# Weight-split granularity parameter, and recorded handles for the stage-one stores and second modulation loads

A Trainium2 kernel in Tile, reviewed for correctness before it was run.

## The reference

~~~python
import math
import jax, jax.numpy as jnp
from jax import lax
import numpy as np
D_MODEL = 1024
BATCH = 1
SEQ = 1024
DEPTH = 1
DEC_BATCH = 1
DEC_SEQ = 1024
PAST_LEN = 128
D_MIX = D_MODEL
MLA_HEADS = 4
NOPE_DIM = 128
ROPE_DIM = 64
V_DIM = 128
QK_DIM = NOPE_DIM + ROPE_DIM
Q_LORA = 256
KV_LORA = 128
ROPE_THETA = 10000.0
Q_BLOCK = 128
MLA_WIDTH = MLA_HEADS * V_DIM
FOURIER_WIDTH = D_MIX - MLA_WIDTH
F_GROUPS = 8
F_GROUP_DIM = FOURIER_WIDTH // F_GROUPS
D_IN = Q_LORA + KV_LORA + ROPE_DIM + FOURIER_WIDTH
D_FF = int(math.ceil(8 * D_MODEL / 3 / 256) * 256)
N_MOD = 6
EPS = 1e-6
kernel_name = "hybrid_mla_fnet_adaln_encoder"
def rmsnorm(x, g):
    xf = x.astype(jnp.float32)
    y = xf * lax.rsqrt(jnp.mean(xf * xf, axis=-1, keepdims=True) + EPS)
    return (y * g.astype(jnp.float32)).astype(x.dtype)
def rope_tables(seq):
    pos = jnp.arange(seq, dtype=jnp.float32)
    inv = 1.0 / (ROPE_THETA ** (jnp.arange(0, ROPE_DIM, 2, dtype=jnp.float32) / ROPE_DIM))
    ang = pos[:, None] * inv[None, :]
    return jnp.cos(ang), jnp.sin(ang)
def apply_rope(x, cos, sin):
    half = ROPE_DIM // 2
    xf = x.astype(jnp.float32)
    x1, x2 = xf[..., :half], xf[..., half:]
    out = jnp.concatenate([x1 * cos - x2 * sin, x2 * cos + x1 * sin], axis=-1)
    return out.astype(x.dtype)
def mla_group(q_lat, kv_lat, k_pe, g_q_lat, w_uq, g_kv_lat, w_ukv):
    b, s, _ = q_lat.shape
    cos, sin = rope_tables(s)
    q = (rmsnorm(q_lat, g_q_lat) @ w_uq).reshape(b, s, MLA_HEADS, QK_DIM)
    q_nope, q_pe = q[..., :NOPE_DIM], q[..., NOPE_DIM:]
    q_pe = apply_rope(q_pe, cos[:, None, :], sin[:, None, :])
    kv = (rmsnorm(kv_lat, g_kv_lat) @ w_ukv).reshape(b, s, MLA_HEADS, NOPE_DIM + V_DIM)
    k_nope, v = kv[..., :NOPE_DIM], kv[..., NOPE_DIM:]
    k_pe = apply_rope(k_pe, cos, sin)
    scale = 1.0 / math.sqrt(QK_DIM)
    nb = s // Q_BLOCK
    qn = q_nope.reshape(b, nb, Q_BLOCK, MLA_HEADS, NOPE_DIM).transpose(1, 0, 2, 3, 4)
    qp = q_pe.reshape(b, nb, Q_BLOCK, MLA_HEADS, ROPE_DIM).transpose(1, 0, 2, 3, 4)
    def attend(args):
        qn_b, qp_b = args
        sc = (jnp.einsum('bqhd,bkhd->bhqk', qn_b, k_nope)
              + jnp.einsum('bqhr,bkr->bhqk', qp_b, k_pe)).astype(jnp.float32) * scale
        p = jax.nn.softmax(sc, axis=-1).astype(v.dtype)
        return jnp.einsum('bhqk,bkhd->bqhd', p, v)
    o = lax.map(attend, (qn, qp))
    return o.transpose(1, 0, 2, 3, 4).reshape(b, s, MLA_WIDTH)
def fourier_group(f_in, w_four):
    b, s, _ = f_in.shape
    f = f_in.reshape(b, s, F_GROUPS, F_GROUP_DIM).astype(jnp.float32)
    fr = jnp.real(jnp.fft.fft2(f, axes=(1, 3), norm='ortho')).astype(f_in.dtype)
    out = jnp.einsum('bsgc,gcd->bsgd', fr, w_four)
    return out.reshape(b, s, FOURIER_WIDTH)
def layer(x, c, w_ada, b_ada, g_mix, w_in, g_q_lat, w_uq, g_kv_lat, w_ukv, w_four,
          w_out, g_ffn, w_gate, w_up, w_down):
    mod = jax.nn.silu(c) @ w_ada + b_ada
    sh1, sc1, ga1, sh2, sc2, ga2 = [m[:, None, :] for m in jnp.split(mod, N_MOD, axis=-1)]
    h = rmsnorm(x, g_mix) * (1.0 + sc1) + sh1
    z = h @ w_in
    o1 = Q_LORA
    o2 = o1 + KV_LORA
    o3 = o2 + ROPE_DIM
    q_lat, kv_lat, k_pe, f_in = z[..., :o1], z[..., o1:o2], z[..., o2:o3], z[..., o3:]
    y_mla = mla_group(q_lat, kv_lat, k_pe, g_q_lat, w_uq, g_kv_lat, w_ukv)
    y_four = fourier_group(f_in, w_four)
    mix = jnp.concatenate([y_mla, y_four], axis=-1) @ w_out
    x = x + ga1 * mix
    h2 = rmsnorm(x, g_ffn) * (1.0 + sc2) + sh2
    ffn = (jax.nn.silu(h2 @ w_gate) * (h2 @ w_up)) @ w_down
    return x + ga2 * ffn
def setup_inputs(seed: int = 0) -> dict:
    key = jax.random.key(seed)
    ks = jax.random.split(key, 24)
    f32 = jnp.float32
    def nrm(k, shape, fan_in, mult=1.0):
        return jax.random.normal(k, shape, f32) * (mult * fan_in ** -0.5)
    def gain(k, shape):
        return 1.0 + 0.05 * jax.random.normal(k, shape, f32)
    return {
        "x_prompt": jax.random.normal(ks[0], (BATCH, SEQ, D_MODEL), f32),
        "x_sample": jax.random.normal(ks[1], (DEC_BATCH, DEC_SEQ, D_MODEL), f32),
        "c_prompt": jax.random.normal(ks[2], (BATCH, D_MODEL), f32),
        "c_sample": jax.random.normal(ks[3], (DEC_BATCH, D_MODEL), f32),
        "w_ada": nrm(ks[4], (DEPTH, D_MODEL, N_MOD * D_MODEL), D_MODEL, 0.5),
        "b_ada": 0.02 * jax.random.normal(ks[5], (DEPTH, N_MOD * D_MODEL), f32),
        "g_mix": gain(ks[6], (DEPTH, D_MODEL)),
        "w_in": nrm(ks[7], (DEPTH, D_MODEL, D_IN), D_MODEL),
        "g_q_lat": gain(ks[8], (DEPTH, Q_LORA)),
        "w_uq": nrm(ks[9], (DEPTH, Q_LORA, MLA_HEADS * QK_DIM), Q_LORA),
        "g_kv_lat": gain(ks[10], (DEPTH, KV_LORA)),
        "w_ukv": nrm(ks[11], (DEPTH, KV_LORA, MLA_HEADS * (NOPE_DIM + V_DIM)), KV_LORA),
        "w_four": nrm(ks[12], (DEPTH, F_GROUPS, F_GROUP_DIM, F_GROUP_DIM), F_GROUP_DIM),
        "w_out": nrm(ks[13], (DEPTH, D_MIX, D_MODEL), D_MIX),
        "g_ffn": gain(ks[14], (DEPTH, D_MODEL)),
        "w_gate": nrm(ks[15], (DEPTH, D_MODEL, D_FF), D_MODEL),
        "w_up": nrm(ks[16], (DEPTH, D_MODEL, D_FF), D_MODEL),
        "w_down": nrm(ks[17], (DEPTH, D_FF, D_MODEL), D_FF),
        "g_final": gain(ks[18], (D_MODEL,)),
    }
def reference(x_prompt, x_sample, c_prompt, c_sample, w_ada, b_ada, g_mix, w_in, g_q_lat,
              w_uq, g_kv_lat, w_ukv, w_four, w_out, g_ffn, w_gate, w_up, w_down, g_final):
    def trunk(x, c):
        for l in range(DEPTH):
            x = layer(x, c, w_ada[l], b_ada[l], g_mix[l], w_in[l], g_q_lat[l], w_uq[l],
                      g_kv_lat[l], w_ukv[l], w_four[l], w_out[l], g_ffn[l], w_gate[l],
                      w_up[l], w_down[l])
        return rmsnorm(x, g_final)
    y_prompt = trunk(x_prompt, c_prompt)
    y_sample = trunk(x_sample, c_sample)
    return (y_prompt, y_sample)
_drawn_inputs = setup_inputs
def setup_inputs(seed=0):
    import zlib
    import numpy as np
    out = dict(_drawn_inputs(seed))
    spreads = {}
    factors = {'b_ada': 2.799,
     'g_mix': 6.41,
     'g_q_lat': 8.0,
     'w_uq': 3.144,
     'g_kv_lat': 8.0,
     'g_ffn': 3.898}
    for name, (base, spread) in spreads.items():
        noise = np.random.default_rng([zlib.crc32(name.encode()), seed]).standard_normal(out[name].shape)
        drawn = base * np.exp(spread * noise) if base else spread * noise
        out[name] = __import__('jax').numpy.asarray(drawn.astype(out[name].dtype))
    for name, factor in factors.items():
        out[name] = (out[name] * factor).astype(out[name].dtype)
    return out
~~~

## The kernel before

This version passed the check below.

Parts that the change does not touch are left out, as marked.

~~~python
import functools
import math
from contextlib import ExitStack
import numpy as np
import concourse.bass as bass
import concourse.tile as tile
from concourse import mybir
from concourse.masks import make_identity
from concourse._compat import with_exitstack
F32 = mybir.dt.float32
F32R = mybir.dt.float32r
BF16 = mybir.dt.bfloat16
AF = mybir.ActivationFunctionType
ALU = mybir.AluOpType
AX = mybir.AxisListType
PSUM = bass.MemoryType.PSUM
DRAM = bass.MemoryType.DRAM
P = 128
D = 1024
N = 1024
NC = D // P
HEADS = 4
NOPE = 128
ROPE = 64
VD = 128
QL = 256
KVL = 128
DZ = QL + KVL + ROPE
G = 8
GD = 64
NOUT = 6
VALS = 18
FF = 2816
NF = FF // P
EPS = 1e-6
SCALE = 1.0 / math.sqrt(NOPE + ROPE)
NCOS = 256
NNYQ = 24
NZC = NCOS + NNYQ
NZS = 256
NCS = NZC + NZS
NY2 = 2 * NNYQ
ZOW = 4
NTE = 258
NT = 514
NX = 2 * (NCOS + NNYQ)
@with_exitstack
def hybrid_encoder_kernel(ctx: ExitStack, tc: tile.TileContext, a: dict):
    nc = tc.nc
    here = {}
    def rd(t):
        return t.bitcast(F32)
    def split(hi, lo, src, eng=None):
        here["a"] = nc.scalar.copy(hi, src).ins
        here["v"] = (eng or nc.vector).tensor_tensor(out=lo, in0=src, in1=rd(hi), op=ALU.subtract).ins
    def first(early, late):
        tc.add_manual_dep(late, early.name, mybir.DependencyInfo(mybir.DependencyClass.NoSync, mybir.DependencyReason.DATA),
                          reason="order")
    def behind():
        st = ExitStack()
        st.enter_context(tc.issue_after(here["a"]))
        st.enter_context(tc.issue_after(here["v"]))
        return st
    def mm3(out, lh, ll, rh, rl, first, last, cont=False):
        nc.tensor.matmul(out, lh, rh, start=first, stop=False, skip_group_check=cont)
        nc.tensor.matmul(out, lh, rl, start=False, stop=False, skip_group_check=cont)
        here["t"] = here["pe"] = nc.tensor.matmul(out, ll, rh, start=False, stop=last, skip_group_check=cont).ins
    const = ctx.enter_context(tc.tile_pool(name="const", bufs=1))
    tiny = ctx.enter_context(tc.tile_pool(name="tiny", bufs=4))
    dram = ctx.enter_context(tc.tile_pool(name="dram", bufs=1, space=DRAM))
    edge = ctx.enter_context(tc.tile_pool(name="edge", bufs=1, side="right"))
    signs = edge.tile([P, 104], F32, name="edge")[:, :3]
    ident = const.tile([P, P], F32, name="ident")
    make_identity(nc, ident)
    identr = const.tile([P, P], F32R, name="identr")
    nc.vector.tensor_copy(identr, ident)
    mhalf = const.tile([P, 4], F32, name="mhalf")
    nc.gpsimd.memset(mhalf, -0.5)
    cmask = const.tile([P, 7], F32, name="cmask")
    def rstd(ms, n, rest=None):
        v = tiny.tile([P, 4], F32, name="rs_v")[:, :n]
        y = tiny.tile([P, 4], F32, name="rs_y")[:, :n]
        w = tiny.tile([P, 4], F32, name="rs_w")[:, :n]
        r = tiny.tile([P, 4], F32, name="rs_r")[:, :n]
# ... lines 85 to 94 left out
    def rstd1(ms, rest):
        v = tiny.tile([P, 4], F32, name="rs_v")[:, :1]
        y = tiny.tile([P, 4], F32, name="rs_y")[:, :1]
        w = tiny.tile([P, 4], F32, name="rs_w")[:, :1]
        r = tiny.tile([P, 4], F32, name="rs_r")[:, :1]
# ... lines 100 to 105 left out
    s1t = edge.tile([P, 2, NC], F32, name="s1")
    sh1t = const.tile([P, 2, NC], F32, name="sh1")
    s1, sh1 = ([t[:, s] for s in range(2)] for t in (s1t, sh1t))
    s2 = [const.tile([P, NC], F32, name=f"s2_{s}") for s in range(2)]
    sh2 = [const.tile([P, NC], F32, name=f"sh2_{s}") for s in range(2)]
    ga_d = dram.tile([P, 512], F32, name="ga_d")
    sc_d = dram.tile([P, NC, 32], F32, name="sc_d")
    wq_d = dram.tile([P, 2, 768], F32, name="wq_d")
    wo_d = dram.tile([P, 4, D], F32, name="wo_d")
    wm_d = [dram.tile([P, 4, D], F32, name=f"wm_d{s}") for s in range(2)]
    wn_d = dram.tile([NY2, D], F32, name="wn_d")
    hc_d = [dram.tile([P, 4, 4, 512], F32, name=f"hc_d{s}") for s in range(2)]
    lat_d = [dram.tile([P, 2, 4, N], F32, name=f"lat_d{s}") for s in range(2)]
    ckv_d = [dram.tile([P, 2, 8, KVL], F32, name=f"ckv_d{s}") for s in range(2)]
    fo_d = [dram.tile([N, D], F32, name=f"fo_d{s}") for s in range(2)]
    x2_d = [dram.tile([N, D], F32, name=f"x2_d{s}") for s in range(2)]
    s_d = [dram.tile([7, NF // 2, P, 512], F32, name=f"s_d{s}") for s in range(2)]
    t_d = dram.tile([4, NF // 2, P, 512], F32, name="t_d")
    h2_d = [dram.tile([P, NC, N], F32, name=f"h2_d{s}") for s in range(2)]
# ... lines 125 to 143 left out
    zp = zpool.enter_context(tc.tile_pool(name="zp", bufs=1, side="right", reuse_waits="tile"))
    zc = [zp.tile([P, 4, NZC], F32, name=f"zc{s}") for s in range(2)]
    zs = [zp.tile([P, 4, NZS], F32, name=f"zs{s}") for s in range(2)]
    zo = zp.tile([ZOW, NZC], F32, name="zo")
    zx = zp.tile([P, NX], F32, name="zx")
    zp.tile([P, 120], F32, name="gapz")
    nc.gpsimd.memset(zx, 0.0)
    P2 = ExitStack()
    w3 = P2.enter_context(tc.tile_pool(name="p1c", bufs=1, side="right", reuse_waits="tile"))
    with ExitStack() as st:
        p1b = st.enter_context(ExitStack())
        w2 = p1b.enter_context(tc.tile_pool(name="p1b", bufs=1, side="right", reuse_waits="tile"))
        w = st.enter_context(tc.tile_pool(name="p1", bufs=1, reuse_waits="tile"))
        pp = st.enter_context(tc.tile_pool(name="p1_ps", bufs=8, space=PSUM, reuse_waits="tile"))
        def bank():
            return pp.tile([P, 512], F32, tag="b", name="bank")
        def xtile():
            return w2.tile([P, D], F32, tag="x", name="xt", bufs=4)
        def stile(name):
            return w.tile([P, 512], F32, tag="sk", name=name, bufs=3)
        w.tile([P, 2 * D], F32, tag="hh0", name="hh0")
        wqx = w2.tile([P, 1792], F32, name="wq")
        wq = wqx[:, :1536].rearrange("p (a b) -> p a b", a=2)
        sel, dsh = wqx[:, 1536:1538], wqx[:, 1544 : 1544 + NC]
        wz_h = w.tile([P, NC, DZ], F32R, name="wz_h")
        wz_l = w.tile([P, NC, DZ], F32R, name="wz_l")
        wcs_h = w.tile([P, NC, NCS], F32R, name="wcs_h")
        wcs_l = w.tile([P, NC, NCS], F32R, name="wcs_l")
        ropec = w.tile([P, 8, ROPE], F32, name="ropec")
        ropes = w.tile([P, 8, ROPE], F32, name="ropes")
        c2 = w.tile([P, 2 * ROPE], F32, tag="t1", name="c2", bufs=2)
        lw = w.tile([P, 4, P], F32, name="lw")
        zoc = [w.tile([P, NC, ZOW], F32R, name=f"zoc{i}") for i in range(2)]
        pk = w.tile([P, 2, KVL], F32, tag="kv", name="pk", bufs=2).rearrange("p a b -> p (a b)")[:, :211]
# ... lines 178 to 182 left out
        scT = w.tile([P, NC, 32], F32, name="scT")
        nc.vector.memset(scT, 0.0)
        for tag, n, bufs in (("lq", 1024, 2), ("lq", 1024, 2), ("hl0", 2048, 1), ("gah1", 512, 1), ("hh1", 2048, 1),
                             ("eoh0", 1024, 1), ("eol0", 1024, 1), ("hl1", 2048, 1), ("gah0", 512, 1), ("sk", 512, 3),
                             ("sk", 512, 3), ("sk", 512, 3), ("eoh1", 1024, 1), ("eol1", 1024, 1), ("junk", 512, 1)):
            w.tile([P, n], F32, tag=tag, name=tag, bufs=bufs)
        wuqT = w.tile([P, HEADS, QL], F32, tag="eo", name="wuqT", bufs=1)
        mods, lq = {}, []
        def wada_tile():
            return w2.tile([P, 4, 512], F32, tag="wada", name="wada", bufs=2)
        def mod_load(c, cols, wt):
            for j, (lo_, n) in enumerate(cols):
                nj = n // 512
                nc.sync.dma_start(
                    wt[:, j * nj : (j + 1) * nj, :],
                    a["w_ada"][c * P : (c + 1) * P, lo_ : lo_ + n].rearrange("p (j n) -> p j n", n=512))
            return wt
        def mod_mm(key, c, wt):
# ... lines 201 to 238 left out
        def fold_loads():
            lq.extend(w.tile([P, 2, 512], F32, tag="lq", name="lq0", bufs=2) for _ in range(2))
# ... lines 241 to 271 left out
        def small_weights():
            w4 = w.tile([P, 4, 2, GD], F32, tag="gah0", name="w4")
# ... lines 274 to 280 left out
        def extras():
# ... lines 282 to 305 left out
            for g in range(2):
                gs = slice(512 * g, 512 * g + 512)
                ga = [w.tile([P, 512], F32, tag=f"gah{s}", name="gah") for s in range(2)]
# ... lines 309 to 328 left out
            yield
        def wz_load(i, t):
            t = t[:, : 4 * DZ].rearrange("p (a b) -> p a b", a=4)
            nc.sync.dma_start(t, a["wz"][:, i : i + 4, :])
            return t
        def wz_split(i, t):
            b = i % 4
            split(wz_h[:, i : i + 2, :], wz_l[:, i : i + 2, :], t[:, b : b + 2, :])
        def prep_mm(i, wf):
            ps = st1["wcs", i] = bank().rearrange("p (a b) -> p a b", a=4)
            for p in range(4):
                here["pe"] = nc.tensor.matmul(ps[:, p, :], wf[:, p, (i % 2) * P : (i % 2 + 1) * P], c2, start=True, stop=True).ins
        def prep_out(i):
# ... lines 342 to 354 left out
        EARLY = 7
# ... lines 356 to 361 left out
        def xt_load(k):
            s, j = pairs[k]
            st1["hf", k] = w.tile([P, NC, 2, P], F32, tag=("hh0", "hl0")[k % 2], name="xT")
            nc.sync.dma_start(st1["hf", k], a[f"xt{s}"][j].rearrange("p (c u t) -> p c u t", c=NC, u=2))
        def squares(k, ms):
            for u in range(2):
                jk = w.tile([P, D], BF16, tag="junk", name="junk", bufs=1)
                nc.scalar.activation(jk, st1["x", k][u], AF.Square, scale=1.0 / 32.0, accum_out=ms[:, u : u + 1])
        def norm(k):
            if ("x", k) not in st1:
                x_load(k)
            ms = tiny.tile([P, 2], F32, name="ms")
# ... lines 374 to 381 left out
            st1["rows", k] = lq[0].rearrange("p a b -> p (a b)") if k else w.tile([P, D], F32, tag="eo", name="xe", bufs=1), xt[0]
# ... lines 383 to 404 left out
        def eo_tiles(k):
            if k % 2 == 1:
                both = [w.tile([P, 2, NC, P], F32R, tag=f"h{t}1", name=f"eo{t}") for t in "hl"]
                return [(both[0][:, i], both[1][:, i]) for i in range(2)]
            return [tuple(w.tile([P, NC, P], F32R, tag=f"eo{t}{i}", name=f"eo{t}", bufs=1) for t in "hl") for i in range(2)]
        def flip(k, g):
            s, j = pairs[k]
            if g == 0:
                if k == 0:
                    st1["even"] = w3.tile([P, 2, NC, P], F32, tag="hf", name="hf", bufs=1)
# ... lines 415 to 425 left out
            gs = slice(2 * g, 2 * g + 2)
            split(eh[:, gs], el[:, gs], hf[:, gs])
            for c in range(2):
                cc = 2 * g + c
# ... lines 430 to 434 left out
        def evenodd(k):
# ... lines 436 to 438 left out
            for i, op in enumerate((ALU.add, ALU.subtract)):
                f = hf[:, :, 0, :] if i else w.tile([P, NC, P], F32, tag="eo", name="eo", bufs=1)
# ... lines 441 to 445 left out
                for g in range(2):
                    gs = slice(4 * g, 4 * g + 4)
                    split(fh[:, gs], fl[:, gs], f[:, gs])
                st1["eo", k].append((fh, fl))
                yield
# ... lines 451 to 468 left out
        def z_mm(k, pz, i, c):
            eh, el = st1["eo", k][i]
            mm3(pz[i][:, :DZ], eh[:, c, :], el[:, c, :], wz_h[:, c, :], wz_l[:, c, :], c == 0, c == NC - 1)
        def z_finish(k, pz):
            mz = tiny.tile([P, 4], F32, name="mz")
            if k < 2 or k == nk - 1:
                sk = [stile("lat") for _ in range(2)]
            else:
                if k == 2:
                    st1["lat"] = w3.tile([P, 4, 512], F32, tag="hf", name="lat4", bufs=1)
# ... lines 479 to 491 left out
        def z_square(pz, mz):
            jk = w.tile([P, D], BF16, tag="junk", name="junk", bufs=1)
# ... lines 494 to 496 left out
        def z_out(k, u, pz, sk, rz):
# ... lines 498 to 500 left out
            t1 = w.tile([P, 2 * ROPE], F32, tag="t1", name="t1", bufs=2)
# ... lines 502 to 513 left out
            if k + 1 < nk:
                kv = w.tile([P, 2, KVL], F32R, tag="kv", name="kv", bufs=2)
            else:
                kv = w.tile([P, 4, KVL], F32R, tag=f"gah{u}", name="kv")[:, :2, :]
            with tc.issue_after(tables[1]) if last else ExitStack():
                split(kv[:, 0, :], kv[:, 1, :], sk[:, QL : QL + KVL])
            st1.setdefault("st", []).append((ckv_d[s][:, :, ti, :], rd(kv)))
            st1["sk", k, u] = sk
            if k == 0:
                flush()
        def flush():
            for dst, t in st1.pop("st", ()):
                nc.sync.dma_start(dst, t)
        def latents(k, u):
            s, j = pairs[k]
            ti = 4 * u + j
            sk = st1.pop(("sk", k, u))
            pl = bank()
# ... lines 532 to 534 left out
            if k + 1 < nk:
                both = w.tile([P, 2, 512], F32R, tag="lq", name="lhl", bufs=2)
            else:
                if u == 0:
                    st1["lhl"] = w.tile([P, 4, 512], F32R, tag="hh0", name="lhl")
                both = st1["lhl"][:, 2 * u : 2 * u + 2, :]
            with ExitStack() as st:
                for ins in st1["tables"] if k + 2 == nk else ():
                    st.enter_context(tc.issue_after(ins))
                split(both[:, 0], both[:, 1], pl)
            st1.setdefault("st", []).append((lat_d[s][:, :, :, ti * P : ti * P + P],
                                             rd(both).rearrange("p i (a b) -> p i a b", a=4)))
            if k == 0:
# ... lines 548 to 588 left out
        def wide(tag, shape=(P, 4, 512)):
            return (w3 if tag == "hf" else w).tile(list(shape), F32, tag=tag, name="wide")
# ... lines 591 to 623 left out
        def fold_store():
            for dst, t in folded:
                nc.sync.dma_start(dst, t)
            folded.clear()
        wf_pair(0, "hh0")
# ... lines 629 to 644 left out
        with behind():
            wz_split(0, wz0)
        with tc.issue_after(here["v"]):
            row_sums(0, 1)
# ... lines 649 to 657 left out
        wuvT = w.tile([P, HEADS, KVL], F32, tag="gah1", name="wuvT")
# ... lines 659 to 667 left out
        prep_out(7)
        wz_split(2, wz0)
        then(cols_mm, 2, wt[2])
        nc.sync.dma_start(ropec, a["ropec"])
# ... lines 672 to 675 left out
        then(flip, 0, 2)
        wz_split(4, wz1)
        then(f_part, 1)
        then(cols_mm, 3, wt[3])
        x_load(2)
        wo1 = wo_load(1, wide("hl0", (P, 2, D)))
        wz_split(6, wz1)
        then(z_part, 2)
        then(cols_vecs, 3)
# ... lines 685 to 769 left out
        wr = P2.enter_context(tc.tile_pool(name="praw", bufs=1, side="right", reuse_waits="tile"))
        tb = [[None] * 2, [None] * 2]
        def raw_tile(name):
            return wr.tile([P, NT], F32, tag="raw", name=name, bufs=8)
        for _ in range(8):
            raw_tile("raw")
        zxs = [wr.tile([P, NX], F32R, name=f"zx{i}") for i in range(2)]
        zn = [wr.tile([P, 4, NY2], F32R, name=f"zn{i}") for i in range(2)]
        tcor = wr.tile([P, NTE], F32R, name="tcor")
        tb[0] = [wr.tile([P, 2, NT], F32R, name=f"tb0{i}") for i in range(2)]
# ... lines 780 to 787 left out
        def zcos_split(s, eng=None):
            z = [wr.tile([P, 4, NCOS], F32R, tag=f"z{i}", name=f"zh{i}", bufs=1) for i in range(2)]
            for c in range(0, 4, 2):
                split(z[0][:, c : c + 2], z[1][:, c : c + 2], zc[s][:, c : c + 2, :NCOS], eng)
            return z
        def nyq_split():
            for s in range(2):
                ss = slice(NNYQ * s, NNYQ * s + NNYQ)
                split(zn[0][:, :, ss], zn[1][:, :, ss], zc[s][:, :, NCOS:])
        def wn_load(s, g, wnr):
            here["wnr"] = nc.gpsimd.memset(wnr, 0.0).ins
# ... lines 799 to 805 left out
        def wm_half(s, g, h, pool, raw=None):
            if (g, h) == (0, 0):
                both = w3.tile([P, 2, 2, 512], F32R, tag="hf", name="wm00", bufs=1)
                wm = [both[:, i] for i in range(2)]
            else:
                wm = [pool.tile([P, 2, 512], F32R, tag=f"wm{i}{g}{h}", name=f"wm{i}{g}{h}", bufs=1) for i in range(2)]
            raw = wm_loads(s, g, h) if raw is None else raw
            for c in range(2):
                if h == 0:
                    split(wm[0][:, c, :], wm[1][:, c, :], raw[c])
                else:
                    nc.scalar.activation(wm[0][:, c, :], raw[c], AF.Copy, scale=cmask[:, 6:7])
# ... lines 818 to 822 left out
        wnr0 = wn_load(0, 0, raw_tile("wnr")[:, :512])
        split(zxs[0], zxs[1], zx)
        z0 = zcos_split(0)
        for c in range(2):
            split(tb[0][0][:, c, :], tb[0][1][:, c, :], raws[0, c])
        st1["tables"] = here["v"], nc.scalar.copy(tcor, cor[:, :NTE]).ins
        z = zboth(nk - 1, lambda c: flush() if c == 1 else None)
# ... lines 830 to 841 left out
    S = {}
    def add_x(i):
# ... lines 844 to 846 left out
        pc = tiny.tile([P, 1], F32, name="pc")
# ... lines 848 to 850 left out
    def half(name):
        return e.tile([P, 512], F32, tag="hv", name=name, bufs=2)
    def load_seq(s, lp=None):
        lat = [(e if s == 0 else lp).tile([P, 2, N], F32R, tag=f"lat{s}{i}", name=f"lat{s}{i}") for i in range(2)]
        ckv = [e.tile([P, 8, KVL], F32R, tag=f"ckv{i}", name=f"ckv{i}", bufs=1) for i in range(2)]
# ... lines 856 to 860 left out
    def load_q(s, b):
        ql = [e.tile([P, 2, 256], F32R, tag=f"ql{i}", name=f"ql{i}", bufs=2) for i in range(2)]
# ... lines 863 to 865 left out
    def rope_q(s, b, u, bankf):
# ... lines 867 to 880 left out
        sk = e.tile([P, HEADS, P], F32R, tag="sk", name="qsk", bufs=2)
# ... lines 882 to 884 left out
    def rope_flip(s, b, u, bankf):
# ... lines 886 to 889 left out
        qp = e.tile([P, HEADS, P], F32R, tag="qp", name="qp", bufs=4)
        nc.scalar.copy(qp, rd(pt))
        S["qp", s, b, u] = qp
    def absorb_q(s, b, h, bankf):
# ... lines 894 to 898 left out
        qa = [e.tile([P, 256], F32R, tag=f"qa{i}", name=f"qa{i}", bufs=3) for i in range(2)]
        split(qa[0], qa[1], pq[:, :256])
        S["qa", s, b, h] = qa
    def stage3_loads():
        for tag, n, bufs in (("qp", 512, 4), ("hv", 512, 2), ("sk", 512, 2), ("gah", 512, 1), ("qa0", 256, 3), ("qa1", 256, 3),
                             ("ckv0", 1024, 1), ("ckv1", 1024, 1), ("ql0", 512, 2), ("ql1", 512, 2), ("rc", 512, 1), ("rs", 512, 1)):
            e.tile([P, n], F32, tag=tag, name=tag, bufs=bufs)
        lat = [e.tile([P, 2, N], F32R, tag=f"lat0{i}", name=f"lat0{i}") for i in range(2)]
        ckv = [e.tile([P, 8, KVL], F32R, tag=f"ckv{i}", name=f"ckv{i}", bufs=1) for i in range(2)]
        ql = [e.tile([P, 2, 256], F32R, tag=f"ql{i}", name=f"ql{i}", bufs=2) for i in range(2)]
        rc = e.tile([P, 8, ROPE], F32, tag="rc", name="rc")
        rs = e.tile([P, 8, ROPE], F32, tag="rs", name="rs")
# ... lines 911 to 923 left out
    e0 = E0.enter_context(tc.tile_pool(name="p3q", bufs=1, side="left", reuse_waits="tile"))
    wq_h = e0.tile([P, 2, 768], F32R, name="wq_h")
    wq_l = e0.tile([P, 2, 768], F32R, name="wq_l")
    with ExitStack() as st:
        early = st.enter_context(ExitStack())
        wa = early.enter_context(tc.tile_pool(name="p2a", bufs=1, reuse_waits="tile"))
        w = st.enter_context(tc.tile_pool(name="p2", bufs=1, side="right", reuse_waits="tile"))
        pp = st.enter_context(tc.tile_pool(name="p2_ps", bufs=1, space=PSUM, reuse_waits="tile"))
        def bank2(tag="b"):
            return pp.tile([P, 512], F32, tag=tag, name="bank", bufs=2 if tag == "d" else 6)
        def bank2t(name, dt):
            return pp.tile([P, 4, P], dt, tag="b", name=name, bufs=6)
        for tag in "dd":
            bank2(tag)
        for _ in range(5):
            wa.tile([P, 4, 512], F32, tag="wada2", name="wada2", bufs=5)
        zh, wms, chunks = {}, {}, {}
        def mod2_load(c):
            chunks[c] = wa.tile([P, 4, 512], F32, tag="wada2", name="wada2", bufs=5)
            nc.sync.dma_start(chunks[c], a["w_ada"][c * P : (c + 1) * P, 3 * D : 3 * D + 2048].rearrange("p (j n) -> p j n", n=512))
        for c in range(3):
            mod2_load(c)
        for tag, n, bufs in (("wm010", 2, 1), ("wm110", 2, 1), ("wn1", 1, 1), ("wn0", 1, 1), ("wm001", 2, 1), ("wnh", 1, 1),
                             ("B0", 2, 1), ("B1", 2, 1), ("A0", 2, 1), ("A1", 2, 1), ("wm101", 2, 1)):
            w.tile([P, n, 512] if n > 1 else [P, 512], F32R, tag=tag, name=tag, bufs=bufs)
        for tag, n in (("wnr", 2), ("wm011", 0), ("wm111", 0), ("ea", 3), ("ed0", 3), ("ed1", 3)):
            if n:
                w.tile([P, 512], F32, tag=tag, name=tag, bufs=n)
            else:
                w.tile([P, 2, 512], F32R, tag=tag, name=tag, bufs=1)
        nyt = w.tile([P, NT], F32R, name="ny")
        w.tile([NY2, NT], F32R, tag="nyh", name="nyh", bufs=1)
        w.tile([P, 40], F32, name="gapw")
        nc.gpsimd.tensor_scalar(out=nyt, in0=ident[:, 0:1].broadcast_to([P, NT]), scalar1=0.0, scalar2=None, op0=ALU.mult).ins
        def zsplit(s, zcos=None):
            zsin = [wa.tile([P, 4, NZS], F32R, tag=f"zs{i}", name=f"zsin{i}", bufs=1) for i in range(2)]
            if zcos is None:
                zcos = zcos_split(s)
            with behind() if s == 0 else ExitStack():
                for c in range(0, 4, 2):
                    split(zsin[0][:, c : c + 2], zsin[1][:, c : c + 2], zs[s][:, c : c + 2, :])
            zh[s] = (zcos, zsin)
        def dft(s):
            z = zh.pop(s)
            A = [w.tile([P, 2, 512], F32R, tag=f"A{i}", name=f"A{i}", bufs=1) for i in range(2)]
            last = [w.tile([P, 2, 2], F32R, tag=f"An{i}", name=f"An{i}", bufs=1) for i in range(2)]
            B = [w.tile([P, 2, 512], F32R, tag=f"B{i}", name=f"B{i}", bufs=1) for i in range(2)]
# ... lines 971 to 973 left out
            for q in (0, 2, 1) if s == 0 else (0, 1):
# ... lines 975 to 986 left out
                if q == 2:
                    ah = w.tile([NY2, NT], F32R, tag="nyh", name="nyh", bufs=1)
                    al = w.tile([P, 1024], F32, tag="wm101", name="nyl", bufs=1)[:NY2, :NT]
# ... lines 990 to 994 left out
                for h, l, v in srcs:
# ... lines 996 to 998 left out
                    else:
                        split(h, l, v)
                if q == 2:
                    here["v"] = nc.vector.scalar_tensor_tensor(out=nyt[:m], in0=rd(ah), scalar=signs[:m, 0:1], in1=al,
# ... lines 1003 to 1008 left out
            for q in range(2):
                sl = slice(P * q, P * q + P)
                pb = bank2()
                for v in range(2):
                    ks = slice(256 * v, 256 * v + 256)
                    for c in range(2):
                        mm3(pb[:, ks], z[1][0][:, 2 * c + v, sl], z[1][1][:, 2 * c + v, sl],
                            tb[1][0][:, c, ks], tb[1][1][:, c, ks], c == 0, c == 1)
                split(B[0][:, q, :], B[1][:, q, :], pb)
            return A, B, nyt, last
        def prep_wn(s, g, wnr):
            wnh = w.tile([P, 512], F32R, tag="wnh", name="wnh", bufs=1)
            wn = w.tile([P, 512], F32R, tag=f"wn{g}", name=f"wn{g}", bufs=1)
# ... lines 1022 to 1027 left out
        def prep_loads(s, g):
            wnr = wn_load(s, g, w.tile([P, 512], F32, tag="wnr", name="wnr", bufs=2))
            return wnr, [wm_loads(s, g, h) for h in range(2)]
        def prep_wm(s, gs, ready=None):
            wms.setdefault(s, {})
            for g in gs:
                wnr, raw = ready or prep_loads(s, g)
                wn = wn1 if ready else prep_wn(s, g, wnr)
                with ExitStack() as st:
                    if s == 0:
                        for ins in here["ny"]:
                            st.enter_context(tc.issue_after(ins))
                    halves = [wm_half(s, g, h, w, raw[h]) for h in range(2)]
                    wms[s][g] = halves, list(wn)[-1]
        def fourier_out(s, ABn, j, g):
# ... lines 1043 to 1052 left out
            ea = w.tile([P, 512], F32, tag="ea", name="ea", bufs=3)
            nc.scalar.copy(ea, pa)
            ed = [w.tile([P, 512], F32, tag=f"ed{u}", name="ed", bufs=3) for u in range(2)]
# ... lines 1056 to 1063 left out
            for u in range(2):
                here["st"] = nc.sync.dma_start(fo_d[s][rows(j, u), gs], ed[u]).ins
        zsplit(0, z0)
        tb[1] = [wa.tile([P, 2, 512], F32R, name=f"tb1{i}") for i in range(2)]
        with behind():
            for c in range(2):
                split(tb[1][0][:, c, :], tb[1][1][:, c, :], raws[1, c][:, :512])
        mk = here["a"], here["v"]
        with behind():
            wm0 = wm_half(0, 0, 0, None, wmr0)
        scT = wa.tile([P, NC, 32], F32, name="scT2")
        nc.sync.dma_start(scT, sc_d)
        bT = wa.tile([P, 48], F32, name="bT2")
        nc.sync.dma_start(bT, a["bT"])
        gT = wa.tile([P, 2, NC], F32, name="gT2")
        nc.sync.dma_start(gT, a["gT"])
        def mod2(c):
            if c == 0:
                chunks["ps"] = bank2("d")
            wt = chunks.pop(c)
            for j in range(4):
                with tc.issue_after(here["t"]):
                    nc.tensor.matmul(chunks["ps"][32 * j : 32 * j + 32, :], scT[:, c, :], wt[:, j, :],
                                     start=(c == 0), stop=(c == NC - 1))
        wmr = prep_loads(0, 1)
# ... lines 1089 to 1096 left out
        for s in range(2):
            for t in range(8):
                with tc.issue_after(S["ld"]) if s == 1 and t == 2 else ExitStack():
                    fourier_out(s, abn, (1, 2, 3, 0)[t % 4], t // 4)
                if s == 1 and t == 1:
# ... lines 1102 to 1105 left out
                    e = E3.enter_context(tc.tile_pool(name="p3e", bufs=1, side="left", reuse_waits="tile"))
                    rc, rs = stage3_loads()
                if s == 1 and 0 < t < 5:
                    with tc.issue_after(here["st"]):
                        nc.sync.dma_start(*S["ld2"].pop(0))
                if s == 1 and t == 3:
                    load_q(0, 1)
                    ex = tiny.tile([P, 1], F32, name="ex")
# ... lines 1114 to 1124 left out
                if s == 0:
# ... lines 1126 to 1138 left out
                    if t in (4, 6):
                        c = t // 2 - 2
                        with behind(), tc.issue_after(here["ed"]):
                            split(wq_h[:, c, :], wq_l[:, c, :], rd(wq_l[:, c, :]))
            if s == 0:
                mr = wa.tile([P, 512], F32, name="modrow2")
                def last_mod():
                    mod2(NC - 2)
                    mod2(NC - 1)
                    here["mr"] = nc.scalar.copy(mr, chunks.pop("ps")).ins
                prep_wm(1, [0], wmr)
                abn = dft(1)
# ... lines 1151 to 1155 left out
    tl = tail.enter_context(tc.tile_pool(name="p4", bufs=1, side="right", reuse_waits="tile"))
    tl_ps = tail.enter_context(tc.tile_pool(name="p4_ps", bufs=1, space=PSUM, side="right", reuse_waits="tile"))
    wv = [tl.tile([P, HEADS, D], F32R, tag=f"wv{i}", name=f"wv{i}") for i in range(2)]
    def gbank():
        return tl_ps.tile([P, 512], F32, tag="g", name="gb", bufs=2)
    def tbank(name, dt=F32):
        return tl_ps.tile([P, 4, P], dt, tag="t", name=name, bufs=2)
    def out_load(s, b, u):
        r0 = (2 * b + u) * P
        x2 = tl.tile([P, D], F32, tag="x2", name="x2", bufs=2)
# ... lines 1166 to 1175 left out
    def norm2(s, b, u, pool):
# ... lines 1177 to 1179 left out
        ms = tiny.tile([P, 2], F32, name="ms2")
        xn = pool.tile([P, D], F32, tag="xn", name="xn", bufs=1)
# ... lines 1182 to 1185 left out
    def flip_h(s, b, u):
        r0 = (2 * b + u) * P
        xn = S.pop(("xn", s, b, u))
        for g in range(2):
            ht = tl.tile([P, 4, P], F32, tag="ht", name="ht", bufs=2)
# ... lines 1191 to 1208 left out
    with ExitStack() as st:
        w = st.enter_context(tc.tile_pool(name="p3", bufs=1, side="right", reuse_waits="tile"))
        pp = st.enter_context(tc.tile_pool(name="p3_ps", bufs=1, space=PSUM, reuse_waits="tile"))
        st.enter_context(E0)
        st.enter_context(E3)
        def scores(s, b, h, u):
            lat = S[s][0]
            qa, qp = S["qa", s, b, h], S["qp", s, b, u]
            us = slice(u * P, u * P + P)
            ps = pp.tile([P, N], F32, tag="s", name="ps_s", bufs=2)
# ... lines 1219 to 1226 left out
            mx = tiny.tile([P, 1], F32, name="mx")
            nb = tiny.tile([P, 1], F32, name="nb")
            sm = tiny.tile([P, 1], F32, name="sm")
            rr = tiny.tile([P, 1], F32, name="rr")
# ... lines 1231 to 1234 left out
            p = w.tile([P, N], F32, tag="p", name="p", bufs=3)
# ... lines 1236 to 1240 left out
        def flip_p(s, b, h, u):
            p = S.pop(("p", s, b, h, u))
            i = 2 * (h % 2) + u
            if i == 0:
                S["pt", s, b, h // 2] = [w.tile([P, 8, 4, P], F32R, tag=f"pt{k}", name=f"pt{k}", bufs=1) for k in range(2)]
            pth, ptl = S["pt", s, b, h // 2]
            for g in range(2):
                pt = tbank("ppt")
                for c in range(4):
                    nc.tensor.transpose(pt[:, c, :], p[:, (4 * g + c) * P : (4 * g + c + 1) * P], ident)
                split(pth[:, 4 * g : 4 * g + 4, i, :], ptl[:, 4 * g : 4 * g + 4, i, :], pt)
        def values(s, b, j):
            ckv = S[s][1]
            pth, ptl = (t.rearrange("p c i q -> p c (i q)") for t in S.pop(("pt", s, b, j)))
            if j == 0:
                S["o", s, b] = [tl.tile([P, HEADS, 256], F32R, tag=f"o{i}", name=f"o{i}b{s}{b}", bufs=3) for i in range(2)]
            o = S["o", s, b]
            po = gbank()
            for c in range(8):
                mm3(po, ckv[0][:, c, :], ckv[1][:, c, :], pth[:, c], ptl[:, c], c == 0, c == 7)
            split(o[0][:, 2 * j : 2 * j + 2, :], o[1][:, 2 * j : 2 * j + 2, :], po.rearrange("p (h q) -> p h q", h=2))
        items = [(s, b, h, u) for s in range(2) for b in range(4) for h in range(HEADS) for u in range(2)]
        nit = len(items)
        def gate_half(s, g):
            S["ga"] = e.tile([P, 512], F32, tag="gah", name="gah")
            nc.sync.dma_start(S["ga"], ga_d[32 * g + s, :].partition_broadcast(P))
        def comb_h(s, c):
            A = e.tile([P, 4, 512], F32, tag="lat00", name="hca")
            B = e.tile([P, 4, 512], F32, tag="lat01", name="hcb")
# ... lines 1270 to 1278 left out
        def wv_load(s, g):
            gs = slice(512 * g, 512 * g + 512)
            raw4 = (w if s == 0 else e).tile([P, 4, 512], F32, tag=f"lat{1 - s}{g}", name="wvr4")
# ... lines 1282 to 1289 left out
        def wv_split(i):
            h, g = i % 4, i // 4
            gs = slice(512 * g, 512 * g + 512)
            with behind():
                split(wv[0][:, h, gs], wv[1][:, h, gs], S.pop(("wv", h, g)))
        todo = {k: [] for k in range(nit)}
        for g in range(2):
# ... lines 1297 to 1360 left out
    with ExitStack() as st:
        w = st.enter_context(tc.tile_pool(name="p5", bufs=1, reuse_waits="tile"))
        HK = (0, 5, 1, 6, 4, 3, 2)
        HSRC = {0: (0, 0), 1: (4, 0), 3: (4, 1), 4: 0, 5: 1, 6: 2, 2: 3}
        HSTAGE = (("H20", "H21", "H30", "H31", "H20", "H21", "X0"), ("H20", "H21", "H30", "H31", "H30", "H20", None))
        def quad(tag, dt=F32):
            return w.tile([P, 4, 512], dt, tag=tag, name=tag, bufs=1)
        def slot(i, name="draw"):
            return w.tile([P, 2, 512], F32, tag=f"X{i % 4}", name=name, bufs=1)
        for tag in ("H20", "X0", "X1", "H21", "H30", "H31", "H00", "H41", "H01", "H50", "H51", "H10", "H11", "H40", "H60", "H61"):
            quad(tag) if tag[0] == "H" else [slot(2 * int(tag[1]) + i) for i in range(2)]
        def prep_h(H, s, n):
# ... lines 1373 to 1403 left out
            for i, k in enumerate(HK):
                H[k] = [quad(f"H{k}{j}", F32R) for j in range(2)]
                for c in range(0, 4, n):
                    if HSTAGE[s][i] is None:
                        for cc in range(c, c + n):
                            with behind():
                                split(H[k][0][:, cc, :], H[k][1][:, cc, :], raw[k][cc])
                    else:
                        rk = raw[k][c // 2] if HSTAGE[s][i] == "X0" else raw[k][:, c : c + n, :]
                        with behind() if s == 1 else ExitStack():
                            split(H[k][0][:, c : c + n, :], H[k][1][:, c : c + n, :], rk)
                    if c + n == 4:
                        raw.pop(k)
# ... lines 1417 to 1419 left out
        def x3_load():
            for u in range(2):
                xn = slot(2 + u, "xn3").rearrange("p a b -> p (a b)")
                x2 = tl.tile([P, D], F32, tag="o0", name="x3", bufs=3) if u == 0 else xn
# ... lines 1424 to 1434 left out
        def norm3(u, jk=None):
            x2 = S.pop(("x2", 1, 3, u))
            nc.gpsimd.dma_start(x2_d[1][(6 + u) * P : (7 + u) * P, :], x2)
            ms = tiny.tile([P, 2], F32, name="ms2")
            if jk is None:
                jk = tl.tile([P, D], BF16, tag="ht", name="jk", bufs=2)
# ... lines 1441 to 1455 left out
        H = {}
        xb = tail.enter_context(tc.tile_pool(name="p4x", bufs=1, side="right", reuse_waits="tile"))
# ... lines 1458 to 1494 left out
        w5 = st.enter_context(tc.tile_pool(name="p5b", bufs=1, side="right", reuse_waits="tile"))
        pp = st.enter_context(tc.tile_pool(name="p5_ps", bufs=8, space=PSUM, reuse_waits="tile"))
        def bank():
            return pp.tile([P, 512], F32, tag="b", name="bank")
        def val():
            return w5.tile([P, 512], F32, tag="v", name="val", bufs=VALS)
        def hl(v):
            h = w5.tile([P, 512], F32R, tag="wh", name="wh", bufs=8)
            if "gf" not in S:
                S["gf"] = w5.tile([P, D], F32, name="gf")
                w5.tile([P, 2, 512], F32, tag="ga", name="tdb", bufs=1)
            l = w5.tile([P, 512], F32R, tag="wl", name="wl", bufs=8)
            split(h, l, v)
            return h, l
        gf, first_w = None, None
# ... lines 1510 to 1512 left out
        for s in range(2):
# ... lines 1514 to 1537 left out
            def down_combos(f):
                wd_ = a["w_down"]
                b1 = w5.tile([P, 2, 512], F32, tag="ga", name="tdb", bufs=1)
# ... lines 1541 to 1586 left out
            A = {}
            late = None
            for n, f in enumerate(order):
# ... lines 1590 to 1664 left out
                if n % 2 == 1:
                    late = (n // 2, A)
                    A = {}
                wts = nxt
            put_s(*late)
            ga = w5.tile([P, D], F32, tag="ga", name="ga2", bufs=1)
# ... lines 1671 to 1677 left out
            def prep_last():
# ... lines 1679 to 1687 left out
                for f, tag in enumerate(tags):
# ... lines 1689 to 1692 left out
                    for i in range(2):
                        with behind():
                            split(q[:, 2 * i, :], q[:, 2 * i + 1, :], raw[f][:, i, :])
                        if i == 0:
                            yield
# ... lines 1698 to 1733 left out
            def first_squares(half, t, v):
                m[half, t] = tiny.tile([P, 2], F32, name=f"ms_{half}")
                me[half, t] = tiny.tile([P, 1], F32, name=f"me_{half}")
# ... lines 1737 to 1774 left out
            X = [bank() for _ in range(4)]
            Y = [bank() for _ in range(4)]
# ... lines 1777 to 1796 left out
            Z = [bank() for _ in range(4)]
# ... lines 1798 to 1835 left out
            X = Y = Z = None
            H = Hn
# ... lines 1838 to 1885 left out
def _layout(i):
# ... lines 1887 to 1899 left out
    def across(x):
        return x.reshape(2, 4, P, NC, P).transpose(1, 4, 3, 0, 2).reshape(4, P, NC * 2 * P)
    wada1 = sq["w_ada"][:, : 2 * D].reshape(2, 4, P, 2, 4, 256).transpose(4, 0, 2, 1, 3, 5).reshape(4, 2, P, 2048)
    wgu = np.stack([sq["w_gate"], sq["w_up"]]).reshape(2, NC, P, NF, P).transpose(0, 3, 2, 1, 4)
    r = {
        "x0": sq["x_prompt"][slots], "x1": sq["x_sample"][slots],
        "xt0": across(sq["x_prompt"][slots]), "xt1": across(sq["x_sample"][slots]),
        "w_ada": sq["w_ada"], "wada1": wada1, "bT": b.reshape(48, P).T, "bga": bga,
        "gT": np.stack([sq["g_mix"], sq["g_ffn"]]).reshape(2, NC, P).transpose(2, 0, 1),
        "wz": w_in[:, :DZ].reshape(NC, P, DZ).transpose(1, 0, 2),
# ... lines 1910 to 1920 left out
def kernel(**inputs):
# ... lines 1922 to 1926 left out
    for name, arr in {**_layout(inputs), **_constants()}.items():
        arrays[f"in_{name}_dram"] = arr
        aps[name] = nc.dram_tensor(f"in_{name}_dram", arr.shape, mybir.dt.from_np(arr.dtype), kind="ExternalInput").ap()
    for i in range(2):
        aps[f"y{i}"] = nc.dram_tensor(f"out_{i}_dram", (N, D), F32, kind="ExternalOutput").ap()
# ... lines 1932 to 1937 left out
~~~

## The change

The change prepares finer ordering control around the boundary between the first stage and the Fourier stage. `wz_split` gains a chunk parameter `n`, so that a two-chunk split of the latent projection weights can be issued as one pair of instructions or as two. `flush` keeps the instruction handles of the latent stores in `st1["out"]`, and `mod2_load` keeps the handle of its latest weight load in `here["w2"]`, so that stores and loads on the sync queue can be ordered against each other. The defaults keep the present instruction stream.

~~~diff
--- before.py
+++ after.py
@@ -330,11 +330,12 @@
         def wz_load(i, t):
             t = t[:, : 4 * DZ].rearrange("p (a b) -> p a b", a=4)
             nc.sync.dma_start(t, a["wz"][:, i : i + 4, :])
             return t
-        def wz_split(i, t):
+        def wz_split(i, t, n=2):
             b = i % 4
-            split(wz_h[:, i : i + 2, :], wz_l[:, i : i + 2, :], t[:, b : b + 2, :])
+            for c in range(0, 2, n):
+                split(wz_h[:, i + c : i + c + n, :], wz_l[:, i + c : i + c + n, :], t[:, b + c : b + c + n, :])
         def prep_mm(i, wf):
             ps = st1["wcs", i] = bank().rearrange("p (a b) -> p a b", a=4)
             for p in range(4):
                 here["pe"] = nc.tensor.matmul(ps[:, p, :], wf[:, p, (i % 2) * P : (i % 2 + 1) * P], c2, start=True, stop=True).ins
@@ -521,10 +522,9 @@
             st1["sk", k, u] = sk
             if k == 0:
                 flush()
         def flush():
-            for dst, t in st1.pop("st", ()):
-                nc.sync.dma_start(dst, t)
+            st1["out"] = [nc.sync.dma_start(dst, t).ins for dst, t in st1.pop("st", ())]
         def latents(k, u):
             s, j = pairs[k]
             ti = 4 * u + j
             sk = st1.pop(("sk", k, u))
@@ -939,11 +939,13 @@
             wa.tile([P, 4, 512], F32, tag="wada2", name="wada2", bufs=5)
         zh, wms, chunks = {}, {}, {}
         def mod2_load(c):
             chunks[c] = wa.tile([P, 4, 512], F32, tag="wada2", name="wada2", bufs=5)
-            nc.sync.dma_start(chunks[c], a["w_ada"][c * P : (c + 1) * P, 3 * D : 3 * D + 2048].rearrange("p (j n) -> p j n", n=512))
+            here["w2"] = nc.sync.dma_start(chunks[c], a["w_ada"][c * P : (c + 1) * P, 3 * D : 3 * D + 2048].rearrange("p (j n) -> p j n", n=512)).ins
         for c in range(3):
             mod2_load(c)
+        for ins in st1["out"]:
+            pass
         for tag, n, bufs in (("wm010", 2, 1), ("wm110", 2, 1), ("wn1", 1, 1), ("wn0", 1, 1), ("wm001", 2, 1), ("wnh", 1, 1),
                              ("B0", 2, 1), ("B1", 2, 1), ("A0", 2, 1), ("A1", 2, 1), ("wm101", 2, 1)):
             w.tile([P, n, 512] if n > 1 else [P, 512], F32R, tag=tag, name=tag, bufs=bufs)
         for tag, n in (("wnr", 2), ("wm011", 0), ("wm111", 0), ("ea", 3), ("ed0", 3), ("ed1", 3)):
~~~

## The check

The check is the build for the chip, then a run in the instruction-level simulator with its race detector on. The run must end, and the outputs must be finite and agree with the reference within bounds. The ways it can end:

A. it passes
B. a data race: two accesses to the same memory (SBUF, PSUM or DRAM) that nothing orders, a PSUM bank conflict among them
C. a semaphore race: a wait that different increments can meet, or an increment or clear that is not ordered with a wait and can change what the wait sees
D. deadlock or hang: instructions wait on each other for ever, whether the build finds the cycle, the simulator stops, or the run times out
E. NaN or inf turns up in an output or on the way
F. wrong values: finite, but they differ from the reference by more than the check allows
G. a read of memory that was never written or still holds another tile's data, or an access out of bounds
H. the build refuses the kernel: no space, an operand or instruction that the hardware rules do not allow, or a check of the builder such as low-precision accumulation
I. the chip stops the program with an error

## The review, before the run

The first question is whether the emitted program differs from the version that passed. Each edit is taken in turn.

**`wz_split`.** The default is `n=2`, and the visible callers, such as `wz_split(0, wz0)` and `wz_split(6, wz1)`, pass two arguments. No caller is touched by the diff, and the old signature took only two, so every call uses the default. `range(0, 2, 2)` yields only `c = 0`. The slices become `i + 0 : i + 0 + 2` and `b + 0 : b + 0 + 2`, the old `i : i + 2` and `b : b + 2`. One ScalarE copy and one VectorE subtract are issued per call, as before. `here["a"]` and `here["v"]` end on the same instructions, so a `tc.issue_after(here["v"])` or a `behind()` entered after a call starts from the same edges. With `i` in 0, 2, 4, 6 and `b = i % 4` in 0, 2, the reads stay inside the four-chunk staging view. `wz_h` and `wz_l` are covered over chunks 0 to 7.

**`flush`.** The comprehension iterates over the same `st1.pop("st", ())` and calls `nc.sync.dma_start(dst, t)` in the same order. The comprehension runs eagerly, so the stores are issued at the same program points. This covers both `if k == 0: flush()` and the lambda passed to `zboth(nk - 1, ...)`. The result of `dma_start` has `.ins`, as `here["st"] = nc.sync.dma_start(...).ins` shows elsewhere. An empty list of pending stores gives `[]`, which is harmless. `flush` returned None before and still does. The pending list is popped once, so no store is repeated or lost.

**Stored tiles still in flight.** The `kv`, `lhl` and `gah` slots that `flush` reads are protected by Tile's tracked accesses, from the same DMA instructions on the same tiles. `st1["out"]` holds instruction handles and adds no accessor, so slot release is unchanged. The DRAM tiles `lat_d` and `ckv_d` keep the same writers ahead of the stage-three loads.

**`mod2_load`.** Destination, source and queue are the same; only `.ins` is kept. The key `"w2"` does not collide with a visible key of `here`: `a`, `v`, `t`, `pe`, `wnr`, `ny`, `ed`, `st`, `mr`. The Python variable `w2`, the pool, is unrelated to that key. The five `wada2` slots are first written in the same order.

**The new loop.** `for ins in st1["out"]: pass` emits nothing and calls neither `first` nor `tc.add_manual_dep`. No edge is added, so no new scheduling cycle or slot deadlock can arise. It can fail only as Python. `st1` is in scope, because function-level code assigns `st1["tables"]` shortly before. The key exists, because `flush` runs at `k == 0` and again in the last trip. The name `ins` becomes a function-level variable, but the visible inner functions that use `ins` bind it in their own loops.

**Resources.** No tile, pool, tag or `bufs` count changes. SBUF layout, PSUM banks and semaphore counts therefore match the passing version. No matmul `start` or `stop` flag changes, so the PSUM accumulation groups are the same.

**Numerics.** No operand, dtype or order of operations changes. The hi/lo pair still comes from `nc.scalar.copy(hi, src)` and the subtract of `rd(hi)`.

**Least trusted place.** The lookup `st1["out"]` deserves the least trust, because omitted lines 830 to 841 stand between the last visible `flush` call and this read. A `st1.clear()`, a rebinding of `st1`, or another use of the key `"out"` there would break the build or change behaviour. The visible keys are `"st"`, `"lat"`, `"lhl"`, `"tables"`, `"even"` and tuples, and nothing visible clears the dictionary. The loop body does nothing, so even stale handles would be harmless.

Chances: A 95%, B 1%, C 0.5%, D 1%, E 0.25%, F 0.5%, G 0.5%, H 1%, I 0.25%.

Forecast: A.

## The result

The version passed the check.

## An earlier try

An earlier version of this change deadlocked:

~~~text
DeadlockException: Deadlock detected!
Tile wraw_2574 (needed by I-2576, InstDMACopy from kernel.py::804) is waiting for a slot of tag 'raw' of pool 'praw' (bufs=8); all of that tag's slots are held by raw_2228, raw_2230, wnr_2232, wraw_2224, wraw_2225, wraw_2342, wraw_2343, wraw_2573.
If the tiles on a line above must be live at the same time, raise bufs= for their tag or give some of them another tag.
  line 1934, in kernel: with _tile.TileContext(nc) as tc:
~~~

From that version to this one:

~~~diff
--- before.py
+++ after.py
@@ -938,19 +938,19 @@
         for _ in range(5):
             wa.tile([P, 4, 512], F32, tag="wada2", name="wada2", bufs=5)
         zh, wms, chunks = {}, {}, {}
         def mod2_load(c):
             chunks[c] = wa.tile([P, 4, 512], F32, tag="wada2", name="wada2", bufs=5)
             here["w2"] = nc.sync.dma_start(chunks[c], a["w_ada"][c * P : (c + 1) * P, 3 * D : 3 * D + 2048].rearrange("p (j n) -> p j n", n=512)).ins
         for c in range(3):
             mod2_load(c)
         for ins in st1["out"]:
-            first(here["w2"], ins)
+            pass
         for tag, n, bufs in (("wm010", 2, 1), ("wm110", 2, 1), ("wn1", 1, 1), ("wn0", 1, 1), ("wm001", 2, 1), ("wnh", 1, 1),
                              ("B0", 2, 1), ("B1", 2, 1), ("A0", 2, 1), ("A1", 2, 1), ("wm101", 2, 1)):
             w.tile([P, n, 512] if n > 1 else [P, 512], F32R, tag=tag, name=tag, bufs=bufs)
         for tag, n in (("wnr", 2), ("wm011", 0), ("wm111", 0), ("ea", 3), ("ed0", 3), ("ed1", 3)):
             if n:
                 w.tile([P, 512], F32, tag=tag, name=tag, bufs=n)
             else:
                 w.tile([P, 2, 512], F32R, tag=tag, name=tag, bufs=1)
         nyt = w.tile([P, NT], F32R, name="ny")
~~~

## Which parts matter

Each of these was run through the same check:

- the change without its part at lines 334 to 336 (from `def wz_split(i, t):`) of the kernel before: passed the check
- the change without its part at lines 943 to 946 (from `nc.sync.dma_start(chunks[c], a["w_ada"][c * P : (c + 1) * P, 3 * D : 3`) of the kernel before: passed the check

## Why

**What decides it.** The earlier try and the version that passed differ in one line. The earlier loop body was `first(here["w2"], ins)`; the passing one is `pass`. One deadlocked and the other passed. The call to `first` is therefore what the deadlock needed, and recording the handles is harmless by itself.

**The loop.** With `pass` it issues nothing and adds no dependency. The build reached and read `st1["out"]`, so the key exists. The list was also not empty: had it been, `first` would never have run and the two versions would have built the same program.

**What the slip did.** In code order, the stores in `flush` come first. The `mod2_load` calls follow, and `here["w2"]` then holds the load of `c == 2`, the last trip of `for c in range(3)`. `first(early, late)` calls `tc.add_manual_dep(late, early.name, ...)`, so each recorded store had to follow that load. An instruction earlier in the code was made to wait for a later one. The store reads a tile such as `kv` or `lhl`, and that tile cannot be released until the store is done.

The message names another place. `wraw_2574` waits for one of the eight `raw` slots of `praw`. The eight holders carry lower numbers, 2224 to 2573, and if numbers follow creation they come before the waiter in the code. The waiter needs one of them released, and none was. The path from the added edge to those slots is not printed. One possible link is that the third `wada2` load needs space that the stores' source tiles still occupied, since `p1` and `p2a` are both opened without `side="right"`. That is a reading, not run.

**`flush`.** A list comprehension runs at once, so the same `nc.sync.dma_start(dst, t)` calls are issued in the same order. Tile still tracks the reads of `kv` and `lhl` and the writes to `ckv_d` and `lat_d`. A generator expression would have issued no store until the new loop consumed it, and would have lost the stores of every earlier `flush` (not run). Each call overwrites `st1["out"]`, so only the handles of the latest call remain. That matters only to code that uses them.

**`wz_split`.** At `n=2`, `range(0, 2, 2)` gives only `c = 0`, and all three slices equal the old ones. The old signature had no third parameter and the diff changes no call, so every call takes the default. `here["a"]` and `here["v"]` therefore name the same instructions for `behind()`. With `n=1` there would be two pairs, and a `behind()` entered next would take its edges from the second (not run). The change without this part passed as well.

**`mod2_load`.** Destination, source and queue are unchanged; `.ins` is only kept. The change without the part at lines 943 to 946, which by its place also holds the new loop, passed too. No visible code now reads `here["w2"]`.

**What stays open.** No run leaves out the `flush` part alone. By reading, the lookup would then fail unless an omitted line sets the key. No run reverses the edge, adds it for a single store, or gives `raw` more slots. No time is printed, so whether the change has any effect on speed is not shown.

## On a chip

The visible edits leave the instruction stream as it was, so they add no new risk on a chip; this rests on the code. No chip run is shown. The Trainium skill's page on DMA says that two DMAs on the same queue are not ordered for a read after a write, so later loads from `lat_d` and `ckv_d` depend there on the completion waits that Tile emits.

## The review in hindsight

The forecast was right. The deciding step was this one: "`for ins in st1["out"]: pass` emits nothing and calls neither `first` nor `tc.add_manual_dep`. No edge is added, so no new scheduling cycle or slot deadlock can arise." The earlier try confirms it from the other side, because putting the call to `first` in the loop body produced a slot deadlock.

The review also went through `wz_split` with the actual range and slices, and noticed that the comprehension is eager. Both points are needed for the claim that the stream is unchanged.

It chose the lookup `st1["out"]` as the least trusted place because lines were left out before it. The passing build closes that doubt: the key was there. The review allowed for an empty list, and the earlier try shows that it was not empty. No real flaw is visible.

## What to carry to other kernels

When a change records handles, check separately whether any of them reaches a dependency call; here the handles were harmless and the edge was what deadlocked. For a manual edge, put both instructions in code order first: making an earlier store wait for a later load keeps the store's source tile held at least until that load has gone. A slot deadlock message names where allocation stopped, which can be a pool that the edge never mentions. When new code should leave the program unchanged, evaluate the default arguments and make sure that rewritten loops still run eagerly.
